# A change to a kernel

A Trainium2 kernel in raw Bass. Each change is traced through the code before it is run; then its result is given, and at the end why.

## The inputs

From the reference program:

~~~python
D_MODEL = 1024
BATCH = 1
SEQ = 512
DEPTH = 1
MEM_TOKENS = 256
D_FF = 2816
NORM_EPS = 1e-6
GDN_HEADS = 4
GDN_HEAD_DIM = 128
GDN_WIDTH = GDN_HEADS * GDN_HEAD_DIM
GDN_CONV = 4
GDN_CHUNK = 64
MOBA_HEADS = 4
MOBA_HEAD_DIM = 64
MOBA_WIDTH = MOBA_HEADS * MOBA_HEAD_DIM
MOBA_BLOCK = 256
MOBA_TOPK = 3
MOBA_Q_BLOCK = 128
MEM_HEADS = 4
MEM_HEAD_DIM = 64
MEM_WIDTH = MEM_HEADS * MEM_HEAD_DIM
D_MIX = GDN_WIDTH + MOBA_WIDTH + MEM_WIDTH
IN_SPLITS = (GDN_WIDTH, GDN_WIDTH, GDN_WIDTH, GDN_WIDTH, GDN_HEADS, GDN_HEADS,
             MOBA_WIDTH, MOBA_WIDTH, MOBA_WIDTH, MEM_WIDTH)
kernel_name = "hymba_gdn_moba_macaron_layer"
_drawn_inputs = setup_inputs
def setup_inputs(seed: int = 0) -> dict:
    key = jax.random.key(seed)
    ks = jax.random.split(key, 24)
    f32 = jnp.float32
    L = DEPTH
    d_in = sum(IN_SPLITS)
    def dense(k, fan_in, fan_out):
        return jax.random.normal(k, (L, fan_in, fan_out), f32) * fan_in ** -0.5
    def gain(k, n):
        return 1.0 + 0.02 * jax.random.normal(k, (L, n), f32)
    dt = jnp.exp(jax.random.uniform(ks[8], (L, GDN_HEADS), f32, math.log(1e-3), math.log(1e-1)))
    return {
        "x": jax.random.normal(ks[0], (BATCH, SEQ, D_MODEL), f32),
        "mem": jax.random.normal(ks[1], (BATCH, MEM_TOKENS, D_MODEL), f32),
        "ffn1_norm": gain(ks[2], D_MODEL),
        "ffn1_w_gate": dense(ks[3], D_MODEL, D_FF),
        "ffn1_w_up": dense(ks[4], D_MODEL, D_FF),
        "ffn1_w_down": dense(ks[5], D_FF, D_MODEL),
        "mix_norm": gain(ks[6], D_MODEL),
        "w_in": dense(ks[7], D_MODEL, d_in),
        "gdn_conv_w": jax.random.normal(ks[9], (L, GDN_CONV, 3 * GDN_WIDTH), f32) * GDN_CONV ** -0.5,
        "gdn_a_log": jnp.log(jax.random.uniform(ks[10], (L, GDN_HEADS), f32, 1.0, 16.0)),
        "gdn_dt_bias": dt + jnp.log(-jnp.expm1(-dt)),
        "gdn_out_norm": gain(ks[11], GDN_HEAD_DIM),
        "moba_q_norm": gain(ks[12], MOBA_HEAD_DIM),
        "moba_k_norm": gain(ks[13], MOBA_HEAD_DIM),
        "mem_norm": gain(ks[14], D_MODEL),
        "w_mem_kv": dense(ks[15], D_MODEL, 2 * MEM_WIDTH),
        "mem_q_norm": gain(ks[16], MEM_HEAD_DIM),
        "mem_k_norm": gain(ks[17], MEM_HEAD_DIM),
        "w_out": dense(ks[18], D_MIX, D_MODEL),
        "ffn2_norm": gain(ks[19], D_MODEL),
        "ffn2_w_gate": dense(ks[20], D_MODEL, D_FF),
        "ffn2_w_up": dense(ks[21], D_MODEL, D_FF),
        "ffn2_w_down": dense(ks[22], D_FF, D_MODEL),
    }
def setup_inputs(seed=0):
    import zlib
    import numpy as np
    out = dict(_drawn_inputs(seed))
    spreads = {}
    factors = {'ffn1_norm': 5.773,
     'mix_norm': 4.022,
     'gdn_out_norm': 20.352,
     'moba_q_norm': 196.241,
     'moba_k_norm': 144.86,
     'mem_norm': 32.981,
     'mem_q_norm': 27.458,
     'mem_k_norm': 33.616,
     'ffn2_norm': 34.517}
    for name, (base, spread) in spreads.items():
        noise = np.random.default_rng([zlib.crc32(name.encode()), seed]).standard_normal(out[name].shape)
        drawn = base * np.exp(spread * noise) if base else spread * noise
        out[name] = __import__('jax').numpy.asarray(drawn.astype(out[name].dtype))
    for name, factor in factors.items():
        out[name] = (out[name] * factor).astype(out[name].dtype)
    return out
~~~

## The kernel

This version passes the check below. Parts that the changes do not touch are left out, as marked.

~~~python
from contextlib import ExitStack
import concourse.bass as bass
from concourse import mybir
F32 = mybir.dt.float32
F32R = mybir.dt.float32r
ALU = mybir.AluOpType
ACT = mybir.ActivationFunctionType
AX = mybir.AxisListType
P = 128
T = 512
NC_ = T // P
D = 1024
# ... lines 13 to 15 left out
FG = 2816 // 256
H = 4
# ... lines 18 to 20 left out
LEVELS = 7
SLOPES = [2.0 ** (-8.0 * (h + 1) / H) for h in range(H)]
U_MEM = 0
U_FFN = [2, 2 + 3 * FG + 12 + 4]
U_IN = 2 + 3 * FG
U_OUT = U_IN + 12
UNITS = U_FFN[1] + 3 * FG
# ... lines 28 to 30 left out
C_REL = C_LEV + LEVELS * P
# ... lines 32 to 40 left out
def build(nc, stream, x_in, mem_in, ab_in, small_in, const_in, out):
    with ExitStack() as ctx:
# ... lines 43 to 68 left out
        rtm, _, _ = place("rtm", [P, 3, NC_])
# ... lines 70 to 74 left out
        rqk, _, _ = place("rqk", [P, 8, NC_])
        ratt, _, _ = place("ratt", [P, 6, NC_, 2])
# ... lines 77 to 84 left out
        qkv, _, _ = place("qkv", [P, 12, T])
# ... lines 86 to 89 left out
        mv, _, _ = place("mv", [P, NC_, M])
        ck, _, _ = place("ck", [P, 2, M])
        cv, _, _ = place("cv", [P, MC, M])
        kt, kt_at, _ = place("kt", [P, NC_, H, P])
        pt, pt_at, _ = place("pt", [P, NC_, H, P])
        xt, xt_at, _ = place("xt", [P, NC_, H, P])
        dec, dec_at, _ = place("dec", [P, H, P])
        at_, _, _ = place("at", [P, 2, H, P])
# ... lines 98 to 104 left out
        slot = (U_OUT - 1) % RING * 2048 * 4
        tmp_at = [(kt_at + two, pt_at + two, xt_at + two), (whi_at + slot, whi_at + slot + two, wlo_at + slot)]
        bm, ysb, xn = ([place(f"{n}{pair}", [P, 2, H, P], at=tmp_at[pair][i])[0] for pair in range(2)]
                       for i, n in enumerate(("bm", "ysb", "xn")))
# ... lines 109 to 111 left out
        ptr, _, _ = place("ptr", [P, 2, NC_, P], at=nxt)
# ... lines 113 to 135 left out
        def level(l):
            return cst[:, C_LEV + l * P:C_LEV + (l + 1) * P]
        def over_heads(ap):
            return ap.unsqueeze(1).broadcast_to([P, H, P])
        def heads(bank):
            return psum[bank][:, :].rearrange("p (h t) -> p h t", h=H)
        def col(c):
            return small[:, c:c + 1]
        (G_A, G_B, G_NEG, G_EXP, G_LN, G_G, G_EB, G_BETA, G_GC, G_GL, G_GT, G_EG, G_EGL, G_ET,
# ... lines 145 to 149 left out
        def gcol(n, h, c):
            return gates[:, n, h * NC_ + c:h * NC_ + c + 1]
        cst_in, small_sem, ab_sem, out_done = (sem(n) for n in ("cst_in", "small_sem", "ab_sem", "out_done"))
# ... lines 153 to 155 left out
        w_hi, w_lo, w_used = sem("w_hi"), sem("w_lo"), sem("w_used")
# ... lines 157 to 177 left out
        prep_ps = [sem(f"prep_ps{i}") for i in range(6)]
        dpre, dexp, eg_ready, rb_read = sem("dpre"), sem("dexp"), sem("eg_ready"), sem("rb_read")
        kt_ready, bv_ready, qe_ready, at_ready, pt_ready = (
            sem(n) for n in ("kt_ready", "bv_ready", "qe_ready", "at_ready", "pt_ready"))
        mkbc_ps, mk_ready = sem("mkbc_ps"), sem("mk_ready")
        b_ready, bt_ps, xt_ps, xt_sb, y_ps, y_sb, xyx_ps, x_upd = (
            sem(n) for n in ("b_ready", "bt_ps", "xt_ps", "xt_sb", "y_ps", "y_sb", "xyx_ps", "x_upd"))
# ... lines 185 to 196 left out
        LAST = LEVELS - 1
        def n_x(pair, l, j):
            return 2 * (LEVELS * pair + l) + j
        def n_t(pair, l, j):
            return 2 * (LEVELS * pair + l - 1) + j
        def n_y(pair, l, j):
            return 2 * (LAST * pair + l - 1) + j
        PREP_BANKS = [(3, 4, 5, 6), (4, 5, 6, 7)]
# ... lines 205 to 208 left out
        jobs = [(kind, h, c) for c in range(NC_) for kind in ("moba", "mem") for h in range(H)]
        NJ = len(jobs)
        JC = 2 * H
        block = ctx.enter_context(nc.Block())
        @block.sync
        def _(sp):
            sp.dma_start(small[:], small_in).then_inc(small_sem, 16)
            for i in range(2):
                sp.dma_start(memx[:, 4 * i:4 * i + 4, :], mem_in[:, 4 * i:4 * i + 4, :]).then_inc(mem_sems[i], 16)
            sp.dma_start(raw[:, 0, :], stream[0:1, :, :].rearrange("o p n -> (o p) n")).then_inc(raw_in[0], 16)
            sp.dma_start(cst[:], const_in).then_inc(cst_in, 16)
            sp.dma_start(raw[:, 1, :], stream[1:2, :, :].rearrange("o p n -> (o p) n")).then_inc(raw_in[1], 16)
            for i in range(4):
                sp.dma_start(x[:, 2 * i:2 * i + 2, :], x_in[:, 2 * i:2 * i + 2, :]).then_inc(x_sem[i], 16)
            sp.dma_start(abr[:], ab_in).then_inc(ab_sem, 16)
            with sp.Fori(1, UNITS // RAW) as i:
                for s in range(RAW):
                    sp.wait_ge(w_lo, RAW * i + (s + 1 - RAW))
                    sp.dma_start(raw[:, s, :], stream[bass.ds(i * RAW + s, 1), :, :].rearrange("o p n -> (o p) n")
                                 ).then_inc(raw_in[s], 16)
            for d in range(KD):
                sp.wait_ge(x_added, 2 * KD * FG - KD + d + 1)
                sp.dma_start(out[:, d, :], x[:, d, :]).then_inc(out_done, 16)
            sp.wait_ge(out_done, 16 * KD)
# ... lines 233 to 238 stand in the diff
                                        whi[:, u % RING, :].bitcast(F32), ALU.subtract).then_inc(w_lo, 1)
# ... lines 240 to 246 stand in the diff
        def _(act):
            A = nc.scalar
            def weight_hi(u, count=None, loads=None):
                count = u if count is None else count
                loads = u // RAW if loads is None else loads
                act.wait_ge(raw_in[u % RAW], loads * 16 + 16)
                if not (isinstance(count, int) and count < RING):
                    act.wait_ge(w_used, count + (1 - RING))
                A.activation(whi[:, u % RING, :], raw[:, u % RAW, :], ACT.Copy).then_inc(w_hi, 1)
            def sqrt(n, width):
                act.wait_ge(mean_ready, n + 1)
                A.activation(root[:, 0:width], msq_[:, 0:width], ACT.Sqrt).then_inc(root_ready, 1)
            def x_parts(stage, gain, ready, unit=None):
                for d in range(KD):
                    if d == 3 and unit is not None:
                        weight_hi(unit)
                    ready(d)
                    A.activation(x_hi[stage][:, d, :], x[:, d, :], ACT.Copy, scale=col(gain + d)).then_inc(a_hi, 1)
                    A.activation(x_sq[stage][:, d, :], x[:, d, :], ACT.Square).then_inc(sq_ready, 1)
            act.wait_ge(small_sem, 16)
            for k in range(KD):
                act.wait_ge(mem_sems[k // 4], 16)
                A.activation(memhi[:, k, :], memx[:, k, :], ACT.Copy, scale=col(S_GMEM + k)).then_inc(mem_hi, 1)
            weight_hi(0)
            A.activation(memsq[:, :, :], memx[:, :, :], ACT.Square).then_inc(mem_sq, 1)
# ... lines 272 to 277 left out
            A.activation(rbc[:, 0:M], psum[2][:, 0:M], ACT.Copy).then_inc(rmbc_sb, 1)
            act.wait_ge(ck_raw, 2)
            A.activation(mksq[:, :, :], ck[:, :, :], ACT.Square).then_inc(ck_sq, 1)
            act.wait_ge(ab_sem, 16)
            A.activation(abhi[:], abr[:], ACT.Copy).then_inc(ab_hi, 1)
            sqrt(1, NC_)
            weight_hi(4)
            sqrt(2, 4 * MC)
            def ffn_last(f, units):
                n0, u0 = 2 * FG * f, U_FFN[f]
                i = FG - 1
                for a in range(2):
                    act.wait_ge(gate_scaled, 2 * i + (n0 + a + 1))
                    A.activation(gbuf[:, a, :], gbuf[:, a, :], ACT.Silu).then_inc(silu_done, 1)
                act.wait_ge(w_used, 3 * i + (u0 - 1))
                for a in range(2):
                    act.wait_ge(h_done, 2 * i + (n0 + a + 1))
                    A.activation(hhi[:, a, :], gbuf[:, a, :], ACT.Copy).then_inc(h_hi, 1)
                for u in units:
                    weight_hi(u)
            def ffn_pair(f, j):
                n0, u0 = 2 * FG * f, U_FFN[f]
                for b in range(2):
                    for a in range(2):
                        act.wait_ge(gate_scaled, 4 * j + (n0 + 2 * b + a + 1))
                        A.activation(gbuf[:, a, :], gbuf[:, a, :], ACT.Silu).then_inc(silu_done, 1)
# ... lines 304 to 306 left out
                    act.wait_ge(w_used, 6 * j + (u0 + 3 * b - 1))
                    for a in range(2):
                        act.wait_ge(h_done, 4 * j + (n0 + 2 * b + a + 1))
                        A.activation(hhi[:, 2 * b + a, :], gbuf[:, a, :], ACT.Copy).then_inc(h_hi, 1)
# ... lines 311 to 313 left out
            with act.Fori(0, FG // 2) as j:
                ffn_pair(0, j)
            ffn_last(0, (U_IN, U_IN + 1))
            x_parts(1, S_GM, lambda d: act.wait_ge(x_added, KD * (FG - 1) + d + 1))
            for n in range(9):
                weight_hi(U_IN + n + 2)
                if n == 0:
                    sqrt(3, NC_)
                if n == 8:
                    act.wait_ge(g_dve, 4)
                    A.activation(gate(G_EG, 3), gate(G_GC, 3), ACT.Exp).then_inc(g_act, 1)
                for q in (2 * n, 2 * n + 1):
                    if q < 12:
                        act.wait_ge(conv_done, q + 1)
                        A.activation(qkv[:, q, :], cout[:, q % 2, :], ACT.Silu).then_inc(qkv_ready, 1)
                        if q < 8:
# ... lines 330 to 332 left out
                            A.activation(sqk[:, q % 4, :], qkv[:, q, :], ACT.Square).then_inc(sqk_ready, 1)
                    else:
                        t = q - 12
                        src = (mq, mk, cq)[t // 2][:, t % 2, :]
                        act.wait_ge(p_evac, q + 1)
                        if t >= 4:
                            act.wait_ge(sqa_used, t - 3)
                        A.activation(sqa[:, t % 4, :], src, ACT.Square).then_inc(sqa_ready, 1)
                if n == 5:
                    sqrt(4, 32)
                if n == 6:
                    act.wait_ge(g_dve, 1)
                    A.activation(gate(G_EXP), gate(G_NEG), ACT.Exp).then_inc(g_act, 1)
                    A.activation(gate(G_EB), gate(G_B), ACT.Exp, scale=-1.0).then_inc(g_act, 1)
                    A.activation(rowmax[:], small[:, S_ALOG:S_ALOG + H], ACT.Exp).then_inc(g_act, 1)
                    act.wait_ge(g_dve, 2)
                    A.activation(gate(G_LN), gate(G_EXP), ACT.Ln).then_inc(g_act, 1)
            def prep_decay(c):
                g = PREP_BANKS[c // 2][0]
                act.wait_ge(dpre, c + 1)
                A.activation(dec[:], dec[:], ACT.Exp).then_inc(dexp, 1)
                A.activation(heads(g), heads(g), ACT.Exp).then_inc(eg_ready, 1)
            def prep_keys(c):
                act.wait_ge(prep_ps[4], c + 1)
# ... lines 357 to 362 stand in the diff
                A.activation(xt[:, 2 * pair + j, :, :], heads(t), ACT.Copy).then_inc(xt_sb, 1)
                if l <= LAST:
                    act.wait_ge(y_ps, n_y(pair, l, j) + 1)
                    A.activation(ysb[pair][:, j, :, :], heads(y), ACT.Copy).then_inc(y_sb, 1)
            def attention(a):
                if a < NJ:
                    kind, h, c = jobs[a]
                    act.wait_ge(nm_ready, a + 1)
                    if a >= 3:
                        act.wait_ge(pt_ps, a - 2)
                    if a >= 2 * JC:
                        act.wait_ge(yn_ready, a // JC - 1)
                    m4 = slice(a % 4, a % 4 + 1)
                    rs = rowsum[:, c % 2, a % JC:a % JC + 1]
                    if kind == "moba":
                        w = P * (c + 1)
                        A.activation(prob[a % 3][:, 0:w], sc[:, a % 2, 0:w], ACT.Exp, bias=negmax[:, m4],
                                     scale=SLOPES[h], accum_out=rs).then_inc(exp_done, 1)
                    else:
                        A.activation(prob[a % 3][:, 0:M], psum[a % 2][:, 0:M], ACT.Exp, bias=negmax[:, m4],
                                     scale=ratt[:, 4 + h // 2, c, h % 2:h % 2 + 1],
                                     accum_out=rs).then_inc(exp_done, 1)
                if 2 <= a < NJ + 2:
                    kind, h, c = jobs[a - 2]
                    n = c + 1 if kind == "moba" else MC
                    act.wait_ge(pt_ps, a - 1)
                    if a >= 4:
                        act.wait_ge(pv_done, a - 3)
                    A.activation(ptr[:, a % 2, 0:n, :], heads(2)[:, 0:n, :], ACT.Copy).then_inc(pt_sb, 1)
                if a >= JC + 3 and (a - 3) % JC == 0:
                    c = (a - 3) // JC - 1
                    act.wait_ge(yt_ps, c + 1)
                    A.activation(ahi[:, 4:8, c * P:(c + 1) * P], heads(2), ACT.Copy).then_inc(yb_hi, 1)
            act.wait_ge(gates_ready, 1)
            prep_decay(0)
            weight_hi(U_IN + 11)
# ... lines 399 to 402 left out
            for l in range(1, LEVELS):
                for j in range(2):
                    level_copy(0, l, j)
                if l in (2, 4):
                    weight_hi(U_IN + 11 + l // 2)
            for j in range(2):
                level_copy(0, LEVELS, j)
            for t in range(H):
                act.wait_ge(p_evac, 22 + t + 1)
                A.activation(z[:, t, :], z[:, t, :], ACT.Silu).then_inc(z_ready, 1)
            for i in range(2):
                prep_decay(2 + i)
                attention(A_PREP + 2 * i)
                prep_keys(2 + i)
                attention(A_PREP + 2 * i + 1)
            attention(A_LEVEL0)
            for l in range(1, LEVELS):
                for j in range(2):
                    level_copy(1, l, j)
                for i in range(2):
                    attention(A_LEVEL + 2 * (l - 1) + i)
            for j in range(2):
                level_copy(1, LEVELS, j)
# ... lines 426 to 440 stand in the diff
                    A.activation(qkv[:, H:2 * H, c * P:(c + 1) * P], heads(6), ACT.Square).then_inc(o_sb, 1)
            weight_hi(U_OUT + 2)
            sqrt(6, 16)
            for h in range(H):
                act.wait_ge(y_tm, h + 1)
                if h == 0:
                    act.wait_ge(exp_done, NJ)
                A.activation(ahi[:, h, :], qkv[:, 8 + h, :], ACT.Copy).then_inc(y_hi, 1)
            weight_hi(U_OUT + 3)
            weight_hi(U_OUT + 4)
            x_parts(2, S_G2, lambda d: act.wait_ge(xo_added, d + 1), U_OUT + 5)
            weight_hi(U_FFN[1] + 2)
            sqrt(7, NC_)
            with act.Fori(0, FG // 2) as j:
                ffn_pair(1, j)
            ffn_last(1, ())
        @block.vector
        def _(dve):
            V = nc.vector
            links = [0]
            def link(ins):
# ... lines 462 to 464 left out
            def mean(n, src, dst, scale):
                V.tensor_scalar(dst, src, scale, EPS, ALU.mult, ALU.add).then_inc(mean_ready, 1)
# ... lines 467 to 484 left out
            def x_stat(stage, n):
# ... lines 486 to 488 left out
                mean(n, psum[4][:, 0:NC_], msq_[:, 0:NC_], 1.0 / D)
                rsqrt(n, NC_, rtm[:, stage, :], rtm_ready)
# ... lines 491 to 553 left out
            def ffn(f):
# ... lines 555 to 559 left out
                with dve.Fori(0, FG // 2) as j:
# ... lines 561 to 610 left out
            abv = psum[6][:, 0:32].rearrange("p (c n) -> p c n", c=NC_)
            for c in range(NC_):
# ... lines 613 to 625 left out
            link(V.reciprocal(gate(G_BETA), gate(G_EB)))
# ... lines 627 to 629 left out
            V.scalar_tensor_tensor(out=gate_hc(G_G), in0=gate_hc(G_LN), scalar=-1.0,
                                   in1=rowmax[:].unsqueeze(2).broadcast_to([P, H, NC_]), op0=ALU.mult,
# ... lines 632 to 643 left out
            link(V.tensor_tensor(gates[:, G_RKB, :], rk, gates[:, G_BETA, :], ALU.mult))
# ... lines 645 to 652 left out
            def prep(c):
                gb, rb, kb, qb = PREP_BANKS[c // 2]
                dve.wait_ge(prep_ps[0], c + 1)
                if c >= 1:
                    dve.wait_ge(at_ready, 4 * c)
                    dve.wait_ge(pt_ready, 4 * c)
                for h in range(H):
                    i = V.scalar_tensor_tensor(out=dec[:, h, :], in0=heads(gb)[:, h, :], scalar=gcol(G_GC, h, c),
                                               in1=negmask, op0=ALU.subtract, op1=ALU.add)
                i.then_inc(dpre, 1)
                dve.wait_ge(prep_ps[1], c + 1)
                dve.wait_ge(dexp, c + 1)
                if c >= 2:
                    dve.wait_ge(b_ready, n_x(1, 0, 0))
                V.tensor_tensor(at_[:, c % 2, :, :], heads(rb), dec[:], ALU.mult).then_inc(rb_read, 1)
                dve.wait_ge(rb_read, c + 1)
                dve.wait_ge(prep_ps[2], c + 1)
                for h in range(H):
                    V.scalar_tensor_tensor(out=at_[:, c % 2, h, :], in0=heads(kb)[:, h, :],
                                           scalar=rqk[:, H + h, c:c + 1], in1=at_[:, c % 2, h, :],
                                           op0=ALU.mult, op1=ALU.mult).then_inc(at_ready, 1)
                dve.wait_ge(prep_ps[3], c + 1)
                for h in range(H):
                    V.scalar_tensor_tensor(out=pt[:, c, h, :], in0=heads(qb)[:, h, :],
                                           scalar=rqk[:, H + h, c:c + 1], in1=dec[:, h, :],
                                           op0=ALU.mult, op1=ALU.mult).then_inc(pt_ready, 1)
# ... lines 679 to 711 stand in the diff
                    dve.wait_ge(xyx_ps, n_y(pair, l, j) + 1)
                    dve.wait_ge(x_upd, n_x(pair, l - 1, j) + 1)
                    V.tensor_tensor(x_j, x_j, heads(INV_BANKS[pair][j][1]), ALU.subtract).then_inc(x_upd, 1)
            def attention(a):
                if a >= JC + 4 and (a - 4) % JC == 0:
                    c = (a - 4) // JC - 1
                    dve.wait_ge(yb_hi, c + 1)
                    V.tensor_tensor(alo[:, 4:8, c * P:(c + 1) * P], heads(2),
                                    ahi[:, 4:8, c * P:(c + 1) * P].bitcast(F32), ALU.subtract).then_inc(yb_lo, 1)
                if a < NJ:
                    kind, h, c = jobs[a]
                    m4 = slice(a % 4, a % 4 + 1)
                    dve.wait_ge(s_ps, a + 1)
                    if a >= 2:
                        dve.wait_ge(exp_done, a - 1)
                    if kind == "moba":
                        w = P * (c + 1)
                        r = ratt[:, h // 2, c, h % 2:h % 2 + 1]
                        rel = cst[:, C_REL + T - w:C_REL + T]
                        link(V.scalar_tensor_tensor(out=sc[:, a % 2, 0:w], in0=psum[a % 2][:, 0:w], scalar=r,
                                                    in1=rel, op0=ALU.mult, op1=ALU.add))
                        link(V.tensor_reduce(rowmax[:, m4], sc[:, a % 2, 0:w], AX.X, ALU.max))
                        V.tensor_scalar(negmax[:, m4], rowmax[:, m4], -SLOPES[h], None, ALU.mult).then_inc(nm_ready, 1)
                    else:
                        r = ratt[:, 4 + h // 2, c, h % 2:h % 2 + 1]
                        link(V.tensor_reduce(rowmax[:, m4], psum[a % 2][:, 0:M], AX.X, ALU.max))
                        V.tensor_scalar(negmax[:, m4], rowmax[:, m4], r, -1.0, ALU.mult,
                                        ALU.mult).then_inc(nm_ready, 1)
                if a >= JC + 2 and (a - 2) % JC == 0:
                    c = (a - 2) // JC - 1
                    dve.wait_ge(pv_done, JC * (c + 1))
                    if c >= 1:
                        dve.wait_ge(yt_ps, c)
                    link(V.reciprocal(rowinv[:], rowsum[:, c % 2, :]))
                    V.tensor_tensor(yn[:].rearrange("p (h e) -> p h e", h=2 * H),
                                    psum[3][:].rearrange("p (h e) -> p h e", h=2 * H),
                                    rowinv[:].unsqueeze(2).broadcast_to([P, 2 * H, DH]),
                                    ALU.mult).then_inc(yn_ready, 1)
# ... lines 750 to 756 stand in the diff
            level_zero(0)
            rsqrt(5, 48, ratt[:].rearrange("p t c e -> p (t c e)"), ratt_ready)
            dve.wait_ge(ratt_ready, 1)
            for h in range(H):
                for t0, s in ((0, SCALE / SLOPES[h]), (4, SCALE)):
# ... lines 762 to 768 stand in the diff
            for t in range(2):
                dve.wait_ge(mkbc_ps, t + 1)
                V.scalar_tensor_tensor(out=mk[:, t, :], in0=psum[t][:], scalar=gain_qk[:, 0:1],
                                       in1=mk[:, t, :], op0=ALU.mult, op1=ALU.mult).then_inc(mk_ready, 1)
# ... lines 773 to 784 stand in the diff
            attention(A_SCAN - 2)
            attention(A_SCAN - 1)
            for a in range(A_SCAN, NJ + 5):
                if a >= A_SCAN + 4 * NC_:
# ... lines 789 to 795 stand in the diff
                    for h in range(H):
# ... lines 797 to 804 stand in the diff
                    else:
                        dve.wait_ge(s_upd, 4 * c)
                        for h in range(H):
# ... lines 808 to 813 stand in the diff
                                        op0=ALU.mult, op1=ALU.mult))
            mean(6, newt[:, 0:16], msq_[:, 0:16], 1.0)
            rsqrt(6, 16, gates[:, G_A, :], dve_chain)
            links[0] += 1
            dve.wait_ge(dve_chain, links[0])
            V.tensor_tensor(gates[:, G_B, :], gates[:, G_A, :], rq, ALU.mult).then_inc(ro_ready, 1)
            dve.wait_ge(z_ready, H)
            for h in range(H):
                yv = qkv[:, 8 + h, :]
                dve.wait_ge(obc_ps, h + 1)
                link(V.scalar_tensor_tensor(out=yv, in0=psum[h][:], scalar=col(S_OG), in1=qkv[:, h, :],
                                            op0=ALU.mult, op1=ALU.mult))
                V.tensor_tensor(yv, yv, z[:, h, :], ALU.mult).then_inc(y_tm, 1)
                if h >= 1:
                    dve.wait_ge(y_hi, h)
                    V.tensor_tensor(alo[:, h - 1, :], qkv[:, 7 + h, :], ahi[:, h - 1, :].bitcast(F32),
                                    ALU.subtract).then_inc(y_lo, 1)
            dve.wait_ge(y_hi, H)
            V.tensor_tensor(alo[:, H - 1, :], qkv[:, 11, :], ahi[:, H - 1, :].bitcast(F32),
                            ALU.subtract).then_inc(y_lo, 1)
            for d in range(KD):
# ... lines 835 to 844 left out
        def _(pe):
            E = nc.tensor
            def split_product(dst, w, act_, n, last, flip=False, used=0):
# ... lines 848 to 850 left out
                for i, (a, b) in enumerate(terms):
                    ins = E.matmul(dst, a, b, start=(n == 0 and i == 0), stop=(n == last and i == 2))
                    if used and i == 0:
                        ins.then_inc(w_used, int(used))
# ... lines 855 to 857 left out
            def x_stats(stage):
                pe.wait_ge(sum_ready, stage + 1)
                for c in range(NC_):
                    i = E.matmul(psum[4][:, c:c + 1], x_sq[stage][:, 0, c * P:(c + 1) * P], ones[:, 0:1],
                                 start=True, stop=True)
                    if c == 0:
                        i.then_inc(w_used, 1)
# ... lines 865 to 867 left out
            def spread_pair(bank, c0, two, used=False):
                for e in range(2):
                    i = E.matmul(psum[bank][e * DH:(e + 1) * DH, c0:c0 + P], two[:, e:e + 1].broadcast_to([P, DH]),
                                 ident, start=True, stop=True)
                    if used and e == 0:
                        i.then_inc(w_used, 1)
                return i
            def x_spread(stage):
                pe.wait_ge(rtm_ready, stage + 1)
                for c in range(NC_):
# ... lines 878 to 887 left out
            pe.wait_ge(cst_in, 16)
            pe.wait_ge(mem_sum, 1)
            for c in range(MC):
                i = E.matmul(psum[3][:, c:c + 1], memsq[:, 0, c * P:(c + 1) * P], ones[:, 0:1],
                             start=True, stop=True)
                if c == 0:
                    i.then_inc(w_used, 1)
# ... lines 895 to 903 left out
            for c in range(MC):
                i = spread(2, c * P, rmem[:, c:c + 1].broadcast_to([P, P]))
                if c == 0:
                    i.then_inc(w_used, 1)
# ... lines 908 to 938 left out
            def ffn(f, stage):
# ... lines 940 to 961 left out
                with pe.Fori(0, FG // 2) as j:
# ... lines 963 to 980 left out
            def in_tile(q, n, a):
                if q >= 4:
                    pe.wait_ge(p_evac, q - 3 if q < 19 else q - 2)
                up_tile(U_IN + n, a, in_bank(q), p_done, used=n >= 2 and a == 0)
            def mv_tile(c):
                q = 18 + c
                pe.wait_ge(p_evac, q - 3 if q < 19 else q - 2)
                for k in range(KD):
                    i = split_product(psum[in_bank(q)][:, 0:M], wparts(U_IN + 9, k, 0, M, 256),
# ... lines 990 to 992 left out
            def att_stats(t):
# ... lines 994 to 996 left out
                for c in range(NC_):
                    m = 2 * (t * NC_ + c)
# ... lines 999 to 1001 left out
            for n in range(9):
                pe.wait_ge(w_lo, U_IN + n + 1)
                if n == 0:
                    for k in range(KD):
                        pe.wait_ge(a_lo, KD + k + 1)
                        i = split_product(psum[0][:], wparts(U_IN, k, 0, P, 256), (ahi[:, k, :], alo[:, k, :]),
# ... lines 1008 to 1016 left out
                if 2 <= n < 6:
                    for t in (2 * n - 4, 2 * n - 3):
                        pe.wait_ge(sqk_ready, t + 1)
                        for c in range(NC_):
                            m = t * NC_ + c
# ... lines 1022 to 1030 left out
                if n == 6:
                    pe.wait_ge(ab_sb, 1)
                    for c in range(NC_):
# ... lines 1034 to 1043 left out
            def prep(c):
                cs = slice(c * P, (c + 1) * P)
                gb, rb, kb, qb = PREP_BANKS[c // 2]
# ... lines 1047 to 1050 left out
                else:
                    pe.wait_ge(kt_ready, 4 * c)
                    pe.wait_ge(bv_ready, 4 * c)
                    pe.wait_ge(pt_ready, 4 * c)
                    pe.wait_ge(qe_ready, c)
                for h in range(H):
                    i = E.matmul(heads(gb)[:, h, :], gcol(G_G, h, c).broadcast_to([P, P]), upper, start=True, stop=True)
                i.then_inc(prep_ps[0], 1)
                for h in range(H):
                    i = E.matmul(heads(rb)[:, h, :], gcol(G_RKB, h, c).broadcast_to([P, P]), ident,
                                 start=True, stop=True)
                i.then_inc(prep_ps[1], 1)
                for h in range(H):
                    i = E.matmul(heads(kb)[:, h, :], qkv[:, 4 + h, cs], qkv[:, 4 + h, cs], start=True, stop=True)
                i.then_inc(prep_ps[2], 1)
                for h in range(H):
                    i = E.matmul(heads(qb)[:, h, :], qkv[:, 4 + h, cs], qkv[:, h, cs], start=True, stop=True)
                i.then_inc(prep_ps[3], 1)
            def prep_turn(c):
                cs = slice(c * P, (c + 1) * P)
                _, rb, kb, _ = PREP_BANKS[c // 2]
                pe.wait_ge(rb_read, c + 1)
                for h in range(H):
                    i = E.transpose(heads(rb)[:, h, :], qkv[:, 4 + h, cs], ident)
                i.then_inc(prep_ps[4], 1)
                pe.wait_ge(at_ready, 4 * (c + 1))
                for h in range(H):
                    i = E.transpose(heads(kb)[:, h, :], qkv[:, 8 + h, cs], ident)
                i.then_inc(prep_ps[5], 1)
            def level_zero(pair):
                c = 2 * pair + 2
                pe.wait_ge(kt_ready, 4 * c)
                pe.wait_ge(bv_ready, 4 * c)
                pe.wait_ge(pt_ready, 4 * c)
                pe.wait_ge(qe_ready, c)
                for j in range(2):
                    pe.wait_ge(b_ready, n_x(pair, 0, j) + 1)
                    for h in range(H):
                        i = E.transpose(heads(INV_BANKS[pair][j][1])[:, h, :], bm[pair][:, j, h, :], ident)
                    i.then_inc(bt_ps, 1)
            def level_turn(pair, l, j):
                pe.wait_ge(x_upd, n_x(pair, l - 1, j) + 1)
                if l >= 2:
                    pe.wait_ge(xt_sb, n_t(pair, l - 1, j) + 1)
                for h in range(H):
                    i = E.transpose(heads(INV_BANKS[pair][j][0])[:, h, :], xn[pair][:, j, h, :], ident)
                i.then_inc(xt_ps, 1)
            def level_first(pair, l):
                for j in range(2):
                    level_turn(pair, l, j)
                    pe.wait_ge(b_ready, n_x(pair, l, j) + 1)
                    for h in range(H):
                        i = E.matmul(heads(INV_BANKS[pair][j][1])[:, h, :], bm[pair][:, j, h, :],
                                     xn[pair][:, j, h, :], start=True, stop=True)
                    i.then_inc(y_ps, 1)
            def level_second(pair, l):
                for j in range(2):
                    pe.wait_ge(xt_sb, n_t(pair, l, j) + 1)
                    pe.wait_ge(y_sb, n_y(pair, l, j) + 1)
                    for h in range(H):
                        i = E.matmul(heads(INV_BANKS[pair][j][1])[:, h, :], xt[:, 2 * pair + j, h, :],
                                     ysb[pair][:, j, h, :], start=True, stop=True)
                    i.then_inc(xyx_ps, 1)
            def attention(a):
# ... lines 1115 to 1130 left out
                if 2 <= a < NJ + 2:
# ... lines 1132 to 1138 left out
                    for b in range(n):
                        i = E.transpose(heads(2)[:, b, :], prob[(a - 2) % 3][:, b * P:(b + 1) * P], ident)
# ... lines 1141 to 1153 left out
                if a >= JC + 3 and (a - 3) % JC == 0:
# ... lines 1155 to 1157 left out
                    for t in range(4):
                        i = E.transpose(heads(2)[:, t, :], yn[:, t * P:(t + 1) * P], ident)
                    i.then_inc(yt_ps, 1)
            prep(0)
            pe.wait_ge(w_lo, U_IN + 10)
# ... lines 1163 to 1172 left out
            for l in range(1, LEVELS):
                level_first(0, l)
                if l <= 4:
                    n = 10 + (l - 1) // 2
                    pe.wait_ge(w_lo, U_IN + n + 1)
                    in_tile(21 + l, n, (l - 1) % 2)
                level_second(0, l)
            for j in range(2):
                level_turn(0, LEVELS, j)
            pe.wait_ge(ratt_ready, 1)
            pe.wait_ge(p_evac, 26)
            for t in range(2):
                for c in range(NC_):
                    i = spread_pair(t, c * P, ratt[:, 2 + t, c, :], used=t == 0 and c == 0)
                i.then_inc(mkbc_ps, 1)
            pe.wait_ge(xt_sb, n_t(1, 1, 0))
            for i in range(2):
                prep(2 + i)
                if i == 0:
                    pe.wait_ge(mk_ready, 2)
                attention(A_PREP + 2 * i)
                prep_turn(2 + i)
                attention(A_PREP + 2 * i + 1)
            level_zero(1)
            attention(A_LEVEL0)
            for l in range(1, LEVELS):
                level_first(1, l)
                attention(A_LEVEL + 2 * (l - 1))
                level_second(1, l)
                attention(A_LEVEL + 2 * (l - 1) + 1)
            for j in range(2):
                level_turn(1, LEVELS, j)
            attention(A_SCAN - 2)
            attention(A_SCAN - 1)
            pe.wait_ge(xt_sb, n_t(2, 1, 0))
            for a in range(A_SCAN, NJ + 5):
                if a >= A_SCAN + 4 * NC_:
# ... lines 1210 to 1215 stand in the diff
                    for h in range(H):
                        i = E.matmul(heads(4)[:, h, :], qkv[:, 4 + h, cs], state[:, c % 2, h, :],
                                     start=True, stop=True)
                    i.then_inc(ks_ps, 1)
                if s == 1:
                    if c >= 1:
                        pe.wait_ge(r_sb, 4 * c)
                    for h in range(H):
                        rhs = rsb[:, h, :] if c >= 1 else qkv[:, 8 + h, cs]
                        i = E.matmul(heads(5)[:, h, :], xt[:, c, h, :], rhs, start=True, stop=True)
                    i.then_inc(v_ps, 1)
                if s == 2:
                    pe.wait_ge(v_sb, c + 1)
                    if c < NC_ - 1:
                        for h in range(H):
                            i = E.matmul(heads(7)[:, h, :], kt[:, c, h, :], vsb[:, h, :], start=True, stop=True)
                        i.then_inc(kv_ps, 1)
                    if c >= 1:
                        pe.wait_ge(o_sb, 2 * c)
                    for h in range(H):
                        if c >= 1:
                            E.matmul(heads(6)[:, h, :], state[:, c % 2, h, :], qkv[:, h, cs], start=True,
# ... lines 1238 to 1244 stand in the diff
                    m = h * NC_ + c
                    i = E.matmul(psum[0][:, m:m + 1], qkv[:, H + h, c * P:(c + 1) * P], ones[:, 0:1],
                                 start=True, stop=True)
            i.then_inc(o_stat, 1)
            order = [4, 5, 6, 7, 0, 1, 2, 3]
            def out_terms(d, ks, used=0):
                for k in ks:
                    terms = split_product(psum[4 + d % 4][:], wparts(U_OUT + d // 2, k, (d % 2) * P, P, 256),
                                          (ahi[:, k, :], alo[:, k, :]), order.index(k), KD - 1,
                                          used=used if k == order[0] else 0)
                return terms
            pe.wait_ge(w_lo, U_OUT + 2)
            pe.wait_ge(yb_lo, NC_)
            for d in range(4):
                out_terms(d, order[:4])
            pe.wait_ge(ro_ready, 1)
            for h in range(H):
                for c in range(NC_):
                    i = spread(h, c * P, gcol(G_B, h, c).broadcast_to([P, P]))
                i.then_inc(obc_ps, 1)
            for d in range(4):
                for k in order[4:]:
# ... lines 1267 to 1269 left out
            for d in range(4, KD):
                if d % 2 == 0:
                    pe.wait_ge(w_lo, U_OUT + d // 2 + 1)
# ... lines 1273 to 1275 left out
def constants():
# ... lines 1277 to 1283 left out
    for l in range(LEVELS):
# ... lines 1285 to 1335 left out
~~~

## The check

Each version is built for the chip and then run in the instruction-level simulator with its race detector on. The run must end, and the outputs must be finite and agree with the reference within bounds. A version can fail by a data race, a semaphore race, a deadlock, NaN or inf, wrong values, a read of memory that it has not written, or a refusal by the build. The simulator fills memory that was never written with NaN and refuses most reads of bytes that still belong to an earlier tile.

## Change 1, to the kernel above

~~~diff
--- before.py
+++ after.py
@@ -233,6 +233,7 @@
         @block.gpsimd
         def _(pool):
             period = RAW * RING
+            MIX = U_IN // period * period + period
             def split(u, count):
                 pool.wait_ge(w_hi, count + 1)
                 nc.gpsimd.tensor_tensor(wlo[:, u % RING, :], raw[:, u % RAW, :],
@@ -240,7 +241,35 @@
             pool.wait_ge(w_lo, 1)
             for s in range(1, period):
                 split(s, s)
-            with pool.Fori(1, UNITS // period) as i:
+            with pool.Fori(1, MIX // period) as i:
+                for s in range(period):
+                    split(s, i * period + s)
+            def masks(pair, l):
+                for j in range(2):
+                    if l == 0:
+                        pool.wait_ge(at_ready, 4 * (2 * pair + j + 1))
+                        if pair == 1:
+                            pool.wait_ge(w_used, U_OUT)
+                            pool.wait_ge(xt_sb, n_t(1, 1, 0))
+                    elif l == 1:
+                        pool.wait_ge(bt_ps, 2 * pair + j + 1)
+                    else:
+                        pool.wait_ge(y_ps, n_y(pair, l - 1, j) + 1)
+                    nc.gpsimd.tensor_tensor(bm[pair][:, j, :, :], at_[:, j, :, :], over_heads(level(l)),
+                                            ALU.mult).then_inc(b_ready, 1)
+            pool.wait_ge(cst_in, 16)
+            for u in range(MIX, U_IN + 12):
+                split(u, u)
+            for l in range(LEVELS):
+                masks(0, l)
+                if l in (3, 5):
+                    u = U_OUT + (l - 3) // 2
+                    split(u, u)
+            for l in range(LEVELS):
+                masks(1, l)
+            for u in range(U_OUT + 2, MIX + 2 * period):
+                split(u, u)
+            with pool.Fori(MIX // period + 2, UNITS // period) as i:
                 for s in range(period):
                     split(s, i * period + s)
         @block.scalar
@@ -357,6 +386,10 @@
                 for h in range(H):
                     A.activation(kt[:, c, h, :], heads(PREP_BANKS[c // 2][1])[:, h, :], ACT.Copy,
                                  scale=gcol(G_ET, h, c)).then_inc(kt_ready, 1)
+                act.wait_ge(prep_ps[5], c + 1)
+                for h in range(H):
+                    A.activation(qkv[:, 8 + h, c * P:(c + 1) * P], heads(PREP_BANKS[c // 2][2])[:, h, :],
+                                 ACT.Copy, scale=gcol(G_BETA, h, c)).then_inc(bv_ready, 1)
             def level_copy(pair, l, j):
                 t, y = INV_BANKS[pair][j]
                 act.wait_ge(xt_ps, n_t(pair, l, j) + 1)
@@ -426,15 +459,16 @@
             attention(A_SCAN - 2)
             attention(A_SCAN - 1)
             for a in range(A_SCAN, NJ + 5):
-                attention(a)
                 if a >= A_SCAN + 4 * NC_:
+                    attention(a)
                     continue
                 c, s = (a - A_SCAN) // 4, (a - A_SCAN) % 4
-                if s == 1:
+                if s == 2:
                     act.wait_ge(v_ps, c + 1)
                     if c >= 1:
                         act.wait_ge(o_ps, c)
                     A.activation(vsb[:], heads(5), ACT.Copy).then_inc(v_sb, 1)
+                attention(a)
                 if s == 3:
                     act.wait_ge(o_ps, c + 1)
                     A.activation(qkv[:, 0:H, c * P:(c + 1) * P], heads(6), ACT.Copy).then_inc(o_sb, 1)
@@ -679,33 +713,11 @@
                 dve.wait_ge(eg_ready, c + 1)
                 V.tensor_tensor(qkv[:, 0:H, c * P:(c + 1) * P], qkv[:, 0:H, c * P:(c + 1) * P], heads(gb),
                                 ALU.mult).then_inc(qe_ready, 1)
-            def prep_values(c):
-                dve.wait_ge(prep_ps[5], c + 1)
-                for h in range(H):
-                    V.tensor_scalar(qkv[:, 8 + h, c * P:(c + 1) * P], heads(PREP_BANKS[c // 2][2])[:, h, :],
-                                    gcol(G_BETA, h, c), None, ALU.mult).then_inc(bv_ready, 1)
-            def mask_level(pair, l, j):
-                if l == 0:
-                    dve.wait_ge(at_ready, 4 * (2 * pair + j + 1))
-                    if pair == 1:
-                        dve.wait_ge(w_used, U_OUT)
-                elif l == 1:
-                    dve.wait_ge(bt_ps, 2 * pair + j + 1)
-                else:
-                    dve.wait_ge(y_ps, n_y(pair, l - 1, j) + 1)
-                V.tensor_tensor(bm[pair][:, j, :, :], at_[:, j, :, :], over_heads(level(l)),
-                                ALU.mult).then_inc(b_ready, 1)
             def level_zero(pair):
                 for j in range(2):
-                    mask_level(pair, 0, j)
-                for j in range(2):
-                    mask_level(pair, 1, j)
+                    dve.wait_ge(bt_ps, 2 * pair + j + 1)
                     V.tensor_tensor(xn[pair][:, j, :, :], over_heads(ident), heads(INV_BANKS[pair][j][1]),
                                     ALU.subtract).then_inc(x_upd, 1)
-            def level_masks(pair, l):
-                if l < LAST:
-                    for j in range(2):
-                        mask_level(pair, l + 1, j)
             def level_update(pair, l):
                 for j in range(2):
                     x_j = xn[pair][:, j, :, :]
@@ -750,7 +762,6 @@
             for c in range(2):
                 prep(c)
                 mv_evacuate(2 * c)
-                prep_values(c)
                 mv_evacuate(2 * c + 1)
             dve.wait_ge(sqa_used, 6)
             mean(5, psum[7][:, 0:48], msq_[:, 0:48], 1.0 / DH)
@@ -762,7 +773,6 @@
                     r = ratt[:, t0 + h // 2, :, h % 2]
                     link(V.tensor_scalar(r, r, s, None, ALU.mult))
             for l in range(1, LEVELS):
-                level_masks(0, l)
                 if l <= 4:
                     evacuate(21 + l, z[:, l - 1, :])
                 level_update(0, l)
@@ -773,12 +783,10 @@
             for i in range(2):
                 prep(2 + i)
                 attention(A_PREP + 2 * i)
-                prep_values(2 + i)
                 attention(A_PREP + 2 * i + 1)
             level_zero(1)
             attention(A_LEVEL0)
             for l in range(1, LEVELS):
-                level_masks(1, l)
                 attention(A_LEVEL + 2 * (l - 1))
                 level_update(1, l)
                 attention(A_LEVEL + 2 * (l - 1) + 1)
@@ -789,7 +797,7 @@
                     attention(a)
                     continue
                 c, s = (a - A_SCAN) // 4, (a - A_SCAN) % 4
-                if s == 0 and c >= 1:
+                if s == 1 and c >= 1:
                     dve.wait_ge(ks_ps, c)
                     if c >= 2:
                         dve.wait_ge(v_ps, c)
@@ -797,8 +805,7 @@
                         V.scalar_tensor_tensor(out=rsb[:, h, :], in0=heads(4)[:, h, :], scalar=gcol(G_SR, h, c),
                                                in1=qkv[:, 8 + h, c * P:(c + 1) * P], op0=ALU.mult,
                                                op1=ALU.add).then_inc(r_sb, 1)
-                attention(a)
-                if s == 2 and c < NC_ - 1:
+                if s == 3 and c < NC_ - 1:
                     dve.wait_ge(kv_ps, c + 1)
                     if c == 0:
                         V.tensor_copy(state[:, 1, :, :], heads(7)).then_inc(s_upd, 4)
@@ -808,6 +815,7 @@
                             V.scalar_tensor_tensor(out=state[:, (c + 1) % 2, h, :], in0=state[:, c % 2, h, :],
                                                    scalar=gcol(G_EGL, h, c), in1=heads(7)[:, h, :],
                                                    op0=ALU.mult, op1=ALU.add).then_inc(s_upd, 1)
+                attention(a)
             dve.wait_ge(o_stat, 1)
             link(V.tensor_tensor(inv0[:, 0:16], rq, rq, ALU.mult))
             link(V.scalar_tensor_tensor(out=newt[:, 0:16], in0=psum[0][:, 0:16], scalar=1.0 / P, in1=inv0[:, 0:16],
@@ -1210,6 +1218,7 @@
                     attention(a)
                     continue
                 c, s = (a - A_SCAN) // 4, (a - A_SCAN) % 4
+                attention(a)
                 cs = slice(c * P, (c + 1) * P)
                 if s == 0 and c >= 1:
                     pe.wait_ge(s_upd, 4 * c)
@@ -1238,7 +1247,6 @@
                                      stop=False)
                         i = E.matmul(heads(6)[:, h, :], vsb[:, h, :], pt[:, c, h, :], start=(c == 0), stop=True)
                     i.then_inc(o_ps, 1)
-                attention(a)
             pe.wait_ge(o_sb, 8)
             for h in range(H):
                 for c in range(NC_):
~~~

### Trace

1. Hunks in order.
 - Pool: adds `MIX`, splits the ring loop into pieces, and adds `masks`, touching `bm`, `at_`, `cst`, `wlo`, `raw`, `whi`, `b_ready`, `w_lo`.
 - ACT `prep_keys`: adds the `qkv[:, 8 + h]` scaling out of the third prep bank, on `prep_ps[5]` and `bv_ready`.
 - ACT scan: `vsb` copy moves from s 1 to s 2, and `attention(a)` follows it.
 - DVE: `prep_values`, `mask_level` and `level_masks` go; `level_zero` keeps a wait on `bt_ps`.
 - DVE scan: `rsb` moves from s 0 to s 1, the state update from s 2 to s 3, `attention(a)` to the end.
 - PE scan: `attention(a)` moves to the front.

2. Which values have `RAW`, `RING` and `period`? Their definitions are left out, so they are derived.
 - `UNITS = U_FFN[1] + 3 * FG`: FG = 11, U_IN = 35, U_OUT = 47, U_FFN[1] = 51, UNITS = 84.
 - SP preloads only `raw[:, 0]` and `raw[:, 1]`, then loops from `i * RAW + s` with i = 1. No printed line loads a unit 2 beforehand, so RAW = 2.
 - `ffn_pair` runs six units per trip (`6 * j`), and slots `u % RING` are static in a loop body, so RING divides 6: it is 2, 3 or 6.

3. Can RING be 6? One slot is `2048 * 4` bytes = 8 KiB, for `whi` and again for `wlo`, so six slots take 96 KiB.
 - Placed at no given address: `qkv` 24, `kt`, `pt`, `xt` 8 each, `at` 4, `dec` 2, `mv` 4, `ck` 2, `cv` 2 = 62 KiB.
 - `raw` is 16. `x`, `ahi`, `alo` are [P, 8, 512] fp32 by their indexing, 48 together; all three are live alongside `qkv`.
 - 62 + 16 + 48 + 96 = 222 KiB, above the about 208 KiB that the Trainium skill's SBUF page leaves usable.
 - ACT also runs three units ahead: `weight_hi(4)` just before an FFN starting at unit 2, and units 51, 52, 53 before the second. Also `weight_hi(U_OUT + 2)` = 49 waits until pair 1, whose temporaries sit in slot 46 % RING, has finished; 49 % 3 = 46 % 3 = 1. So RING = 3 and period = 6.

4. Pool's list of units, by hand with period 6.
 - `MIX = U_IN // period * period + period` = 30 + 6 = 36.
 - `range(1, period)`: units 1 to 5. `Fori(1, MIX // period)` = trips 1 to 5: units 6 to 35.
 - `range(MIX, U_IN + 12)`: units 36 to 46.
 - In pair 0, `if l in (3, 5)`: `u = U_OUT + (l - 3) // 2` gives 47 and 48.
 - `range(U_OUT + 2, MIX + 2 * period)` = range(49, 48): empty.
 - `Fori(MIX // period + 2, UNITS // period)` = trips 8 to 13: first unit 8 * 6 + 0 = 48, last 83.
 Unit 48 appears twice. For RING = 2 the period is 4 and the loop restarts at 44, repeating units 44 to 48. Only the excluded 12 would join up exactly (range(49, 60), then 60).

5. Does any wait make the second split of 48 harmless? It runs `pool.wait_ge(w_hi, count + 1)` with count 48, so w_hi >= 49, already met at the first split. It reads `raw[:, 0, :]` and `whi[:, 0, :]` and writes `wlo[:, 0, :]`.
 - After the first split, w_lo = 49. SP at i = 25, s = 0 waits `RAW * i + (s + 1 - RAW)` = 50 + 1 - 2 = 49 and then loads unit 50 into `raw[:, 0, :]`, incrementing `raw_in[0]`.
 - Pool never waits on `raw_in`. ACT is the engine that does, in `weight_hi(U_OUT + 3)`, after the scan; its w_hi increment would be number 51, while Pool waits for 49. Pool's last waits in `masks(1, l)` are on `y_ps`, which come before that ACT line.
 - So the DMA write of `raw[:, 0, :]` and Pool's second read of it are ordered by nothing. The DMA probably lands much earlier in time, but no wait says so.

6. The output side of the same instruction. PE waits `w_lo, U_OUT + 2` = 49, which the first split satisfies, and reads unit 48 (output tiles 2 and 3) from `whi` and `wlo` slot 0. Pool's second write of `wlo[:, 0, :]` carries no wait on PE, and PE carries no wait for it: w_lo >= 49 was met earlier. That is a second unordered pair. Its value would be raw unit 50 minus hi of unit 48, which is not a low part of anything, so output would be wrong as well.

7. The extra increment then shifts w_lo by one: the duplicate makes it 50 before unit 49 is split. SP's unit 51, i = 25, s = 1, waits for 25 * 2 + (2 - 2) = 50 and may overwrite `raw[:, 1, :]` while ACT and Pool still need unit 49 there. A third race follows. w_hi is unshifted, so Pool does not hang on its remaining units.

8. Could an earlier deadlock come first, from splits placed before masks? Unit 46 needs w_hi 47 from `weight_hi(U_IN + 11)`, issued after `prep_decay(0)`, which needs no mask. Unit 47 is converted after ACT's level 2 copies, which need masks up to l = 2; Pool splits it after l = 3. Unit 48 is converted after level 4, split after l = 5. No cycle is visible.

9. Are the masks legal and ordered? `bm`, `at_` and `cst` are SBUF, so Pool needs no PSUM. l = 1 waits `bt_ps`, l >= 2 waits `y_ps`, the last readers of the same `bm`. Pair 1 adds `xt_sb, n_t(1, 1, 0)` = 14 and w_used 47 for the ring slot. DVE overwrites `at_` in prep(2) only after b_ready 14. These close.

10. ACT's `bv` copy waits `prep_ps[5]`, which follows at_ready 4 * (c + 1); PE's `bv_ready` waits count four per chunk as before. DVE reads the scaled `qkv` only in the scan, behind `ks_ps` from PE, which passed bv_ready. `G_BETA` is made before the RKB gate on DVE; the `gates_ready` producer is left out.

11. Scan: PE s 0 gives `ks_ps`, DVE answers at s 1 before its `attention`, PE s 1 waits `r_sb`; ACT s 2 copies `vsb`, PE s 2 waits `v_sb`; DVE s 3 takes `kv_ps`; PE at the next s 0 waits `s_upd`. Each answer precedes the helper call on its engine, and the PE helper's left-out lines show no contradiction.

12. Weighing: the scan and masks hold as printed. The Pool unit list repeats unit 48, whose read of `raw[:, 0, :]` is unordered with the DMA of unit 50, and whose write of `wlo[:, 0, :]` is unordered with PE. The forecast is a data race, with wrong values behind it if the race went unreported. The remaining doubt is the unseen RAW and RING.

Verdict before the run: it fails with a data race (chance of passing: 14 in 100).

### Result

The version failed with a data race.

~~~text
RaceCondition: Single-core race (core 0)
READ(raw_52) without proper synchronization with prior op WRITE(raw_52) that updates raw_in0 to 416, but this READ only waited on raw_in0 >= 400. The prior op is SDMA packets on HWDGE queue of SP (qSPDynamicHW) engines 0,1,2,3,4,5,6,7,8,9,10,11,12,13,14,15 (#59 on engine 0).
Prior Instruction I-148 :  SP DMACopy out=[dt.float32@raw_52_set:[[4096, 128], [1, 2048]], R64[SP_bcreg0_lo:SP_bcreg0_hi]] in=[dt.float32@stream_set:R[SP_tmp_146][[2048, 128], [1, 2048]], R64[SP_bcreg0_lo:SP_bcreg0_hi]] queue=qSPDynamicHW mode=Copy oob_is_err=True cce_op=AluOpType.bypass single_packet=False ant_dge_precooked=True  update:S[raw_in0]+=16
Current Instruction I-319 :  PL TensorTensor wait:S[w_hi]>=R[Pool_tmp_316] out=[dt.float32r@wlo_54_set:[[6144, 128], [1, 2048]]] in=[dt.float32@raw_52_set:[[4096, 128], [1, 2048]], dt.float32@whi_53_set:[[6144, 128], [1, 2048]]] op=AluOpType.subtract  update:S[w_lo]++1
~~~

## Trying a fix

Steps 4 and 5 found this. On `raw_in0`, 400 is unit 48's load and 416 is unit 50's; I-319, the looped split, waits on a `w_hi` register and reads `raw` again for unit 48. The explicit range and the loop start must meet after unit 49, at 54.

~~~diff
--- before.py
+++ after.py
@@ -268,7 +268,7 @@
             for l in range(LEVELS):
                 masks(1, l)
-            for u in range(U_OUT + 2, MIX + 2 * period):
+            for u in range(U_OUT + 2, MIX + 3 * period):
                 split(u, u)
-            with pool.Fori(MIX // period + 2, UNITS // period) as i:
+            with pool.Fori(MIX // period + 3, UNITS // period) as i:
                 for s in range(period):
                     split(s, i * period + s)
~~~

With period 6 the explicit splits become 49 to 53 and the loop covers 54 to 83, so every unit is split once and `w_lo` ends at 84. The `w_hi` wait again stands for the right load of `raw`. The five unrolled splits add no wait that depends on a later Pool step. What remains is a fault in the moved scan steps that the race hid; their printed waits close, but the helpers are partly left out. Chance of passing: 88 in 100.

The patched version passed the check.

The run confirms that the explicit splits 49 to 53 and a loop from 54 satisfy the check; the patched version was not run on a chip. It cures the fault: each unit is split once, with no wait added, and Pool keeps its masks. The patch gives up nothing of the change. Dropping the split of 48 after `masks(0, 5)` would be another place, but would put that split behind pair 1's masks.

## Why change 1 failed

The deciding rule is the checker's, as its message states: a read must be ordered with the write before it. Before the change, one uniform loop protected these lines: `range(1, period)` ended at 5 and `Fori(1, UNITS // period)` began at 6, so no unit came twice.

A chip would be exposed too (not run): the Trainium skill's overview says that engines synchronise only through semaphores, and the surplus `w_lo` count releases later waits one unit early.

The trace in hindsight. The forecast was right. Step 4 decided it with "Unit 48 appears twice", and step 5 named the exact pair. Steps 2 and 3 inferred RAW and RING from other printed lines, their definitions being left out, with unseen placements in the space sum; the row lengths printed in the message, 4096 for `raw_52` and 6144 for `wlo_54` at 2048 per unit, settle them as 2 and 3. Steps 6 and 7 named two further faults, the second write of `wlo[:, 0, :]` and the extra `w_lo` count; the message reports neither, and the patched version, which splits 48 once, has neither. Steps 10 and 11 leaned on left-out lines, for the gates producer and PE's helper; the later pass agrees with them.

To carry over. When a uniform ring loop is cut into pieces, list every unit number across the pieces with the real period and check that each occurs exactly once; a repeated unit re-reads a released slot and shifts the semaphore count.
